# Key-score banks in the query phase, with a new spread of gathered rows over the query, C and V phases

A Trainium2 kernel in raw Bass, reviewed for correctness before it was run.

## The reference

~~~python
import math
import jax, jax.numpy as jnp
from jax import lax
import numpy as np
D_MODEL = 1024
BATCH = 1
SEQ = 1024
DEPTH = 1
HEAD_DIM = 64
POOL_WINDOWS = (2, 4, 8, 16)
POOL_GROUP = 64
POOL_WIDTH = POOL_GROUP * len(POOL_WINDOWS)
ATTN_CONFIGS = ((128, 1), (512, 4), (2048, 16))
HEADS_PER_GROUP = 4
N_ATTN_HEADS = HEADS_PER_GROUP * len(ATTN_CONFIGS)
ATTN_WIDTH = N_ATTN_HEADS * HEAD_DIM
MIX_WIDTH = POOL_WIDTH + ATTN_WIDTH
IN_PROJ_WIDTH = POOL_WIDTH + 3 * ATTN_WIDTH
ATTN_BLOCK = 64
PEER_HEADS = 8
PEER_N_KEYS = 128
PEER_N_EXPERTS = PEER_N_KEYS * PEER_N_KEYS
PEER_HALF = 128
PEER_QUERY_DIM = 2 * PEER_HALF
PEER_TOPK = 16
PEER_CHUNK = 128
RMS_EPS = 1e-6
NEG_INF = -1e30
kernel_name = "hybrid_pool_dilated_alibi_peer_block"
def rms_norm(x, g):
    xf = x.astype(jnp.float32)
    y = xf * lax.rsqrt(jnp.mean(xf * xf, axis=-1, keepdims=True) + RMS_EPS)
    return (y * g.astype(jnp.float32)).astype(x.dtype)
def alibi_slopes():
    return jnp.asarray(2.0 ** (-8.0 * np.arange(1, N_ATTN_HEADS + 1) / N_ATTN_HEADS), dtype=jnp.float32)
def multiscale_pool(p, w_pool, pool_scale):
    B, S, C = p.shape
    pf = p.astype(jnp.float32)
    csum = jnp.concatenate([jnp.zeros((B, 1, C), jnp.float32), jnp.cumsum(pf, axis=1)], axis=1)
    pos = jnp.arange(S)
    outs = []
    for gi, w in enumerate(POOL_WINDOWS):
        sl = slice(gi * POOL_GROUP, (gi + 1) * POOL_GROUP)
        lo = jnp.clip(pos - w // 2, 0, S)
        hi = jnp.clip(pos + w // 2, 0, S)
        cg = csum[..., sl]
        mean = (cg[:, hi] - cg[:, lo]) / (hi - lo).astype(jnp.float32)[None, :, None]
        outs.append(mean - pf[..., sl])
    pooled = jnp.stack(outs, axis=2)
    mixed = jnp.einsum('bsgc,gcd->bsgd', pooled, w_pool.astype(jnp.float32))
    return (mixed.reshape(B, S, C) * pool_scale.astype(jnp.float32)).astype(p.dtype)
def dilated_window_attention(q, k, v, window, dilation, slopes):
    B, S, H, Dh = q.shape
    L = S // dilation
    half = window // (2 * dilation)
    nb = -(-L // ATTN_BLOCK)
    Lp = nb * ATTN_BLOCK
    def to_sub(t):
        return t.reshape(B, L, dilation, H, Dh).transpose(0, 2, 1, 3, 4)
    qs = jnp.pad(to_sub(q), ((0, 0), (0, 0), (0, Lp - L), (0, 0), (0, 0)))
    qb = qs.reshape(B, dilation, nb, ATTN_BLOCK, H, Dh)
    def key_blocks(t):
        ts = jnp.pad(to_sub(t), ((0, 0), (0, 0), (ATTN_BLOCK, Lp - L + ATTN_BLOCK), (0, 0), (0, 0)))
        ts = ts.reshape(B, dilation, nb + 2, ATTN_BLOCK, H, Dh)
        return jnp.concatenate([ts[:, :, :-2], ts[:, :, 1:-1], ts[:, :, 2:]], axis=3)
    kb = key_blocks(k)
    vb = key_blocks(v)
    scale = 1.0 / math.sqrt(Dh)
    scores = jnp.einsum('brnqhc,brnkhc->brnhqk', qb.astype(jnp.float32), kb.astype(jnp.float32)) * scale
    qi = jnp.arange(nb)[:, None] * ATTN_BLOCK + jnp.arange(ATTN_BLOCK)[None, :]
    kj = jnp.arange(nb)[:, None] * ATTN_BLOCK - ATTN_BLOCK + jnp.arange(3 * ATTN_BLOCK)[None, :]
    rel = kj[:, None, :] - qi[:, :, None]
    valid = (jnp.abs(rel) <= half) & (kj[:, None, :] >= 0) & (kj[:, None, :] < L)
    dist = (dilation * jnp.abs(rel)).astype(jnp.float32)
    bias = -slopes[None, :, None, None] * dist[:, None]
    scores = jnp.where(valid[:, None], scores + bias, NEG_INF)
    m = jnp.max(scores, axis=-1, keepdims=True)
    pexp = jnp.exp(scores - m)
    den = jnp.sum(pexp, axis=-1, keepdims=True)
    lse = (m + jnp.log(den))[..., 0]
    o = jnp.einsum('brnhqk,brnkhc->brnqhc', (pexp / den).astype(v.dtype), vb)
    o = o.reshape(B, dilation, Lp, H, Dh)[:, :, :L].transpose(0, 2, 1, 3, 4).reshape(B, S, H, Dh)
    lse = lse.transpose(0, 1, 2, 4, 3).reshape(B, dilation, Lp, H)[:, :, :L]
    lse = lse.transpose(0, 2, 1, 3).reshape(B, S, H)
    return o, lse
def peer_ffn(h, w_q, subkeys, u, v):
    B, S, D = h.shape
    n_chunks = (B * S) // PEER_CHUNK
    hc = h.reshape(n_chunks, PEER_CHUNK, D)
    def chunk(ht):
        q = (ht @ w_q).reshape(PEER_CHUNK, PEER_HEADS, 2, PEER_HALF)
        s = jnp.einsum('thpc,hpnc->thpn', q.astype(jnp.float32), subkeys.astype(jnp.float32))
        sv, si = lax.top_k(s, PEER_TOPK)
        cand_s = sv[:, :, 0, :, None] + sv[:, :, 1, None, :]
        cand_i = si[:, :, 0, :, None] * PEER_N_KEYS + si[:, :, 1, None, :]
        cand_s = cand_s.reshape(PEER_CHUNK, PEER_HEADS, PEER_TOPK * PEER_TOPK)
        cand_i = cand_i.reshape(PEER_CHUNK, PEER_HEADS, PEER_TOPK * PEER_TOPK)
        top_s, top_pos = lax.top_k(cand_s, PEER_TOPK)
        expert = jnp.take_along_axis(cand_i, top_pos, axis=-1)
        gate = jax.nn.softmax(top_s, axis=-1)
        ue = u[expert]
        ve = v[expert]
        act = jax.nn.gelu(jnp.einsum('thkd,td->thk', ue, ht).astype(jnp.float32), approximate=False)
        return jnp.einsum('thk,thkd->td', (gate * act).astype(ht.dtype), ve)
    return lax.map(chunk, hc).reshape(B, S, D)
def setup_inputs(seed: int = 0) -> dict:
    key = jax.random.key(seed)
    ks = jax.random.split(key, 12)
    f32 = jnp.float32
    x = jax.random.normal(ks[0], (BATCH, SEQ, D_MODEL), f32)
    g_mix = 1.0 + 0.02 * jax.random.normal(ks[1], (DEPTH, D_MODEL), f32)
    w_in = jax.random.normal(ks[2], (DEPTH, D_MODEL, IN_PROJ_WIDTH), f32) * D_MODEL ** -0.5
    w_pool = jax.random.normal(ks[3], (DEPTH, len(POOL_WINDOWS), POOL_GROUP, POOL_GROUP), f32) * POOL_GROUP ** -0.5
    pool_scale = 1.0 + 0.02 * jax.random.normal(ks[4], (DEPTH, POOL_WIDTH), f32)
    w_out = jax.random.normal(ks[5], (DEPTH, MIX_WIDTH, D_MODEL), f32) * MIX_WIDTH ** -0.5
    g_ffn = 1.0 + 0.02 * jax.random.normal(ks[6], (DEPTH, D_MODEL), f32)
    w_peer_q = jax.random.normal(ks[7], (DEPTH, D_MODEL, PEER_HEADS * PEER_QUERY_DIM), f32) * D_MODEL ** -0.5
    peer_subkeys = jax.random.normal(ks[8], (DEPTH, PEER_HEADS, 2, PEER_N_KEYS, PEER_HALF), f32) * PEER_HALF ** -0.5
    peer_u = jax.random.normal(ks[9], (DEPTH, PEER_N_EXPERTS, D_MODEL), f32) * D_MODEL ** -0.5
    peer_v = jax.random.normal(ks[10], (DEPTH, PEER_N_EXPERTS, D_MODEL), f32) * PEER_HEADS ** -0.5
    g_final = 1.0 + 0.02 * jax.random.normal(ks[11], (D_MODEL,), f32)
    return {"x": x, "g_mix": g_mix, "w_in": w_in, "w_pool": w_pool, "pool_scale": pool_scale,
            "w_out": w_out, "g_ffn": g_ffn, "w_peer_q": w_peer_q, "peer_subkeys": peer_subkeys,
            "peer_u": peer_u, "peer_v": peer_v, "g_final": g_final}
def reference(x, g_mix, w_in, w_pool, pool_scale, w_out, g_ffn, w_peer_q, peer_subkeys,
              peer_u, peer_v, g_final):
    B, S, D = x.shape
    slopes = alibi_slopes()
    for layer in range(DEPTH):
        h = rms_norm(x, g_mix[layer])
        proj = h @ w_in[layer]
        p = proj[..., :POOL_WIDTH]
        q = proj[..., POOL_WIDTH:POOL_WIDTH + ATTN_WIDTH].reshape(B, S, N_ATTN_HEADS, HEAD_DIM)
        k = proj[..., POOL_WIDTH + ATTN_WIDTH:POOL_WIDTH + 2 * ATTN_WIDTH].reshape(B, S, N_ATTN_HEADS, HEAD_DIM)
        v = proj[..., POOL_WIDTH + 2 * ATTN_WIDTH:].reshape(B, S, N_ATTN_HEADS, HEAD_DIM)
        pool_out = multiscale_pool(p, w_pool[layer], pool_scale[layer])
        outs, lses = [], []
        for gi, (window, dilation) in enumerate(ATTN_CONFIGS):
            hs = slice(gi * HEADS_PER_GROUP, (gi + 1) * HEADS_PER_GROUP)
            o, lse = dilated_window_attention(q[:, :, hs], k[:, :, hs], v[:, :, hs],
                                              window, dilation, slopes[hs])
            outs.append(o)
            lses.append(lse)
        alpha = jax.nn.softmax(jnp.stack(lses, axis=2), axis=2)
        attn = (jnp.stack(outs, axis=2).astype(jnp.float32) * alpha[..., None]).astype(x.dtype)
        attn = attn.reshape(B, S, ATTN_WIDTH)
        mixed = jnp.concatenate([pool_out, attn], axis=-1) @ w_out[layer]
        x = x + mixed
        x = x + peer_ffn(rms_norm(x, g_ffn[layer]), w_peer_q[layer], peer_subkeys[layer],
                         peer_u[layer], peer_v[layer])
    return rms_norm(x, g_final)
_drawn_inputs = setup_inputs
def setup_inputs(seed=0):
    import zlib
    import numpy as np
    out = dict(_drawn_inputs(seed))
    spreads = {}
    factors = {'g_mix': 3.025, 'pool_scale': 9.841, 'g_final': 7.991, 'g_ffn': 8.0}
    for name, (base, spread) in spreads.items():
        noise = np.random.default_rng([zlib.crc32(name.encode()), seed]).standard_normal(out[name].shape)
        drawn = base * np.exp(spread * noise) if base else spread * noise
        out[name] = __import__('jax').numpy.asarray(drawn.astype(out[name].dtype))
    for name, factor in factors.items():
        out[name] = (out[name] * factor).astype(out[name].dtype)
    return out
~~~

## The kernel before

This version passed the check below.

Parts that the change does not touch are left out, as marked.

~~~python
import concourse.bass as bass
from concourse import mybir
from contextlib import ExitStack
F32 = mybir.dt.float32
F32R = mybir.dt.float32r
U32 = mybir.dt.uint32
BF16 = mybir.dt.bfloat16
ALU = mybir.AluOpType
ACT = mybir.ActivationFunctionType
AX = mybir.AxisListType
P = 128
D = 1024
S = 1024
KC = D // P
NT = S // P
HALF = 512
DH = 64
GROUPS = 3
DIL = (1, 4, 16)
NRES = DIL
SPAN = 64
EPS = 1e-6
PH = 8
TOP = 16
NK = 128
FAR = 3.0e38
IN_PIECES = 2 + 6 * GROUPS
OUT_PIECES = KC
Q_PIECES = 2 * PH
W_OUT0 = IN_PIECES
W_Q0 = W_OUT0 + OUT_PIECES
W_U0 = W_Q0 + Q_PIECES
NGT = 3
DT = NT - NGT
DS = DT * P
MH = DS // 2
TT = (3, DT - 3)
TW = 32
STRIPS = DS // TW
PAIRS = STRIPS // 2
BODIES = NK // 2
ROWS = NGT * P
RING = 8
Q_ITEM0 = 12
ITEMS = NK + Q_PIECES
ITEM_BODIES = ITEMS // 2
BODY1 = (Q_ITEM0 + 2 * Q_PIECES) // 2
GATHER_ITEM = 8
EXP_BODY = 39
B0 = 43
ROWS_TURN = 4
C0 = B0 + STRIPS
TURN_AT = ((0, KC - 2), (1, 0), (1, 2))
ROWS_EARLY = 4
ROWS_QUERY = 5
ROWS_TILE = 22
ROWS_Q = 2 * ROWS_EARLY + ROWS_QUERY * Q_PIECES
ROWS_FRONT = ROWS_Q + ROWS_TILE * DT + ROWS_TURN
ROWS_PAIR = 16
ROWS_C = ROWS_FRONT + ROWS_PAIR * PAIRS
ROWS_BODY_C = 7
EARLY = 20
EARLY_TILES = 2
ROW_ITEMS = ROWS + EARLY_TILES * EARLY
ORDER = (0, 1, 2, 3, 5, 6, 7, 4)
GT = 8
NG = NK // GT
VJ = 4
RA = 5
G_PART = 4
G_PARTS = 4
UNIT = 512
KEPT = 3
FIRST = KEPT + 1
UNITS_G = GT // VJ + GT
N_UNITS = UNITS_G * NG
VT = NGT
DR = 8
ROWS_UNIT = (2, 2, 2, 2, 2, 3, 2, 2, 3, 2)
ROWS_UNIT0 = (0, 0, 0, 0, 1, 2, 1, 2, 2, 1)
ROWS_UNIT_LAST = (2, 2, 2, 2, 2, 3, 5, 3, 4, 2)
FIRST_V = ((0,), (1, 2), (3, 4, 5), (6, 7))
AR = 6
VR = 6
LATE_ROWS = VT * P - EARLY_TILES * EARLY
CUT1, CUT2, CUT3 = TOP, TOP + 3 * 8, TOP + 3 * 8 + 4 * 4
CANDS = CUT3 + 8
def query_of(t):
    m = t - Q_ITEM0
    return m // 2 if 0 <= m < 2 * Q_PIECES and m % 2 == 0 else None
def chunk_of(t):
    return t - min(max((t - Q_ITEM0 + 1) // 2, 0), Q_PIECES)
def stores_before(t):
    return sum(1 for k in range(t % 2, t, 2) if query_of(k) is None)
def unit(n):
    g, u = divmod(n, UNITS_G)
    if g == 0 and u < 4:
        u = (u + 2) % 4
    return (g, None, u) if u < 2 else (g, u - 2, None)
def unit_of(g, j):
    return UNITS_G * g + (j if g == 0 and j < 2 else j + 2)
def first_of(g, f):
    return UNITS_G * g + (f + 2 if g == 0 else f)
def rows_added(n):
    g, u = divmod(n, UNITS_G)
    if g == 0:
        return sum(ROWS_UNIT0[:u])
    per_unit = ROWS_UNIT if g + 1 < NG else ROWS_UNIT_LAST
    return sum(ROWS_UNIT0) + sum(ROWS_UNIT) * (min(g, NG) - 1) + (
        sum(per_unit[:u]) if g < NG else sum(ROWS_UNIT_LAST) - sum(ROWS_UNIT))
def early_before(n):
    return max(n - ROWS_C, 0) * EARLY * EARLY_TILES // (ROW_ITEMS - ROWS_C)
def row_item(n):
    k = early_before(n)
    return (n - k, None) if early_before(n + 1) == k else (None, k)
def late_first(t):
    return EARLY if t < EARLY_TILES else 0
LATE = sorted((((c - late_first(t) + 0.5) / (P - late_first(t)), t, c)
               for t in range(VT) for c in range(late_first(t), P)))
def late_row(k):
    return LATE[k][1:]
def late_previous(k):
    return max((m for m in range(k) if LATE[m][1] == LATE[k][1]), default=None)
PAIR_ORDER = (("k", 0), ("k", 1), ("t", 0), ("t", 1), ("t", 2), ("k", 2), ("t", 3), ("k", 3), ("t", 4), ("k", 4),
              ("t", 5), ("t", 6), ("k", 5), ("t", 7), ("k", 6), ("k", 7))
LAST_KEPT = 5
QT = S // 4
WO_EARLY = 3
UNITS = 16
def v_tiles(g):
    if g == 2:
        return [(r * SPAN, SPAN) for r in range(NRES[2])]
    length = S // NRES[g]
    out = []
    for r in range(NRES[g]):
        for x in range(length // P + 1):
            lo, hi = max(x * P - SPAN, 0), min(x * P + SPAN, length)
            out.append((r * length + lo, hi - lo))
    return out
def turned_tiles(g):
    return [(b * P, P) for b in range(NT)] if g == 2 else v_tiles(g)
def window(g, b):
    if g == 2:
# ... lines 144 to 152 left out
def build(nc, x, g_mix, w_in, w_pool, pool_scale, w_out, g_ffn, w_q, subkeys, u, u_rows, v, g_final,
          ident_c, iota_c, bias01_c, bias2_c, sel_c, edge_c, inv_c, out):
    ctx = ExitStack()
    with ctx:
# ... lines 157 to 159 left out
        def sem(name):
            return ctx.enter_context(nc.semaphore(name))
# ... lines 162 to 190 left out
        PADW = S + 16
# ... lines 192 to 244 left out
        bank = [ctx.enter_context(nc.psum_tensor(f"bank{k}", [P, HALF], F32)) for k in range(6)]
        wide = ctx.enter_context(nc.psum_tensor("wide", [P, 2 * HALF], F32))
        bank += [wide[:, 0:HALF], wide[:, HALF:2 * HALF]]
        act_d = nc.dram_tensor("act_d", [NK, P, DS], F32).ap()
        g_d = nc.dram_tensor("g_d", [STRIPS, P, NK, TW], F32).ap()
        x1_d = nc.dram_tensor("x1_d", [NT, P, D], F32).ap()
# ... lines 251 to 292 left out
        sc_done = sem("sc_done")
        sc_free = sem("sc_free")
        r_st = sem("r_st")
        g_e = sem("g_e")
# ... lines 297 to 357 left out
        PJ_IN = banks
        for n in range(Q_PIECES):
            PIECE_BANKS.append(PJ_IN + n + 1)
        PJ_ALL = PIECE_BANKS[-1]
        def parts_by(g, k):
# ... lines 363 to 365 left out
            if k < 12:
                return k + 1
            return 12 + min((k - 11) * (tiles + 2) // 3, tiles)
        def v_turned(g, c):
            return ot[:, 2 * g + c, :]
        FINAL = [FIRST, *range(DT, NT), KEPT, *range(KEPT)]
# ... lines 372 to 375 left out
        def half_width(h):
            return TT[h % 2] * P
        ROW_AT = [n * ROWS_PAIR // 4 for n in range(4 * PAIRS + 1)]
        AL_LESS, AL_ALL = 5, 14
        BC_BANKS = (3, 4, 5, 2)
        BC_AHEAD = 6
# ... lines 382 to 385 left out
        LO_BANKS = 2 * NT
# ... lines 387 to 409 left out
        def _(sp):
# ... lines 411 to 447 left out
            sp.dma_start(sk[:, :, :], subkeys).then_inc(sk_in, 16)
            for n in range(2, Q_PIECES):
                load_piece(W_Q0 + n, wq_d[n])
            def load_item(t):
# ... lines 452 to 458 left out
            load_item(1)
            for t in range(2 * BODY1):
                load_item(t + 2)
                if t:
                    store_item(t - 1)
            with sp.Fori(BODY1, B0) as it:
                for s in range(2):
                    sp.wait_ge(lo_done, it * 2 + (W_U0 + s + 1))
                    sp.dma_start(w_raw[:, s, :], u_d[it * 2 + (2 + s - Q_PIECES)]).then_inc(raw_in[s], 16)
                    sp.wait_ge(act_done, it * 4 + 2 * s)
                    sp.dma_start(act_d[it * 2 + (s - 1 - Q_PIECES)], act_st[:, 1 - s, :]).then_inc(act_out[1 - s], 16)
            def store_strip(st):
                sp.wait_ge(gs_done, 8 * st + 8)
                sp.dma_start(g_d[st], g_st[:, st % 2, :, :]).then_inc(g_out[st % 2], 16)
            for t in range(2 * B0, 2 * C0):
                load_item(t + 2)
                store_item(t - 1)
                if t % 2 == 0 and t > 2 * B0:
                    store_strip(t // 2 - B0 - 1)
                if t == 2 * C0 - 4:
                    sp.wait_ge(xp_done, NGT)
# ... lines 480 to 503 left out
            load_a(sp, AR)
            for g in range(NG):
                for u in range(UNITS_G):
                    n = UNITS_G * g + u
                    if n + AR + 1 < N_UNITS:
                        load_a(sp, n + AR + 1)
                    if g and u < 2:
                        load_g(sp, g, 1, u + 2)
                    elif g + 1 < NG and u == 3:
                        load_first(sp, g + 1)
                    elif g + 1 < NG and 4 <= u < 8:
                        load_g(sp, g + 1, 0, u - 4)
                    elif g + 1 < NG and u >= 8:
                        load_g(sp, g + 1, 1, u - 8)
            sp.wait_ge(vl_done, NK)
            sp.wait_ge(pd_done, unit_of(NG - 1, VJ - 1) + 1)
            for i in range(KEPT):
                sp.dma_start(y[i][:, :], x1_d[i]).then_inc(yk_in, 16)
# ... lines 522 to 528 left out
        def _(pool):
# ... lines 530 to 532 left out
            for n in range(IN_PIECES):
                lower(n, w_lo[:, n % 2, :], w_hi[:, n % 2, :])
            for n in range(OUT_PIECES):
                lower(W_OUT0 + n, wo[n][:, 1, :], wo[n][:, 0, :])
            for n in range(Q_PIECES):
                lower(W_Q0 + n, w_lo[:, n % 2, :], w_hi[:, n % 2, :])
            def lower_u(it, s):
                pool.wait_ge(hi_done, it * 2 + (W_U0 + s + 1))
                nc.gpsimd.tensor_tensor(w_lo[:, s % 2, :], w_raw[:, s % 2, :], w_hi[:, s % 2, :],
                                        ALU.subtract).then_inc(lo_done, 1)
            def gather_u(k):
                if k >= RING:
                    pool.wait_ge(row_used, k - RING + 1)
                r, e = row_item(k)
                if e is None:
                    if r % P == 0:
                        pool.wait_ge(ids_done, r // P + 1)
                    nc.gpsimd.indirect_dma_start(u_row[k % RING][:, :], None, u_rows,
                                                 bass.IndirectOffsetOnAxis(ids[:, r:r + 1], 0)
                                                 ).then_inc(row_in[k % RING], 16)
                else:
                    c = e % EARLY_TILES * P + e // EARLY_TILES
                    nc.gpsimd.indirect_dma_start(u_row[k % RING][:, :], None, v_rows,
                                                 bass.IndirectOffsetOnAxis(ids[:, c:c + 1], 0)
                                                 ).then_inc(row_in[k % RING], 16)
            asked = [0]
            def gathers_u(upto):
                while asked[0] < min(upto, ROW_ITEMS):
                    gather_u(asked[0])
                    asked[0] += 1
            def rows_by(t):
                if t < 2 * BODY1:
                    return min(max(2 * (t - Q_ITEM0), 0), 2 * ROWS_EARLY) + ROWS_QUERY * max(t - Q_ITEM0 - 2, 0) // 2
                return ROWS_Q + (ROWS_FRONT - ROWS_Q) * (t - 2 * BODY1) // (2 * B0 - 2 * BODY1)
            for t in range(2 * B0):
                lower_u(0, t)
                if t == GATHER_ITEM:
                    pool.wait_ge(x1_first, 16)
                    pool.wait_ge(x1_out, 16 * (NT - 1))
                    pool.wait_ge(xp_done, 1)
                if t >= GATHER_ITEM:
                    gathers_u(rows_by(t) + 5)
            for n in range(4 * PAIRS):
                if n:
                    pool.wait_ge(gj_done, 4 * n + 1)
                lower_u(B0 + n // 2, n % 2)
                gathers_u(ROWS_FRONT + RING + ROW_AT[n + 1])
            for n in range(2 * (ITEM_BODIES - C0)):
                lower_u(C0 + n // 2, n % 2)
                gathers_u(ROWS_C + RING - 2 + (n + 1) * ROWS_BODY_C // 2)
            gathers_u(ROW_ITEMS)
            def gather_d(k):
                if k >= DR:
                    pool.wait_ge(yd_done, k - DR + 1)
                t, c = late_row(k)
                c += t * P
                nc.gpsimd.indirect_dma_start(d_row[k % DR][:, :], None, v_rows,
                                             bass.IndirectOffsetOnAxis(ids[:, c:c + 1], 0)).then_inc(d_in[k % DR], 16)
            pool.wait_ge(row_used, ROW_ITEMS)
            for k in range(2):
                pool.wait_ge(g_out[k], 16 * PAIRS)
            for k in range(LATE_ROWS):
                gather_d(k)
        @block.scalar
        def _(act):
            def upper(n, dst):
                act.wait_ge(raw_in[n % 2], 16 * (n // 2 + 1))
                nc.scalar.activation(dst, w_raw[:, n % 2, :], ACT.Copy).then_inc(hi_done, 1)
            def upper_slot(n, m):
                if m >= 2:
                    act.wait_ge(pj_done, PIECE_BANKS[m - 2])
                upper(n, w_hi[:, n % 2, :])
            def norm_stats(k, i):
                norm_squares(k, i)
                norm_root(k, i)
# ... lines 608 to 667 left out
            def projections(g):
# ... lines 669 to 682 left out
                for m in range(4):
# ... lines 684 to 690 left out
                    yield
                for j, (_, rows) in enumerate(turned_tiles(g)):
                    take(vt[g % 2][0:rows, j, :], lambda b: b[0:rows, 0:4 * DH])
                    yield
            for _ in projections(0):
# ... lines 696 to 741 left out
            def take_query(hp):
# ... lines 743 to 746 left out
                take(q2[:, hp % 2, 0:ROWS], lambda b: b[:, 0:ROWS])
            for hp in range(Q_PIECES):
                take_query(hp)
                m = IN_PIECES + hp + 2
                upper_slot(W_Q0 + hp + 2, m)
            def take_item(t):
# ... lines 753 to 756 left out
                elif hp == 0:
                    act.wait_ge(sc_done, Q_PIECES)
                elif hp >= 2:
                    act.wait_ge(sc_done, Q_PIECES + 2 * (hp - 1))
                for hf in range(2):
                    cols = slice(hf * MH, (hf + 1) * MH)
# ... lines 763 to 766 left out
            def gelus(it, s):
                act.wait_ge(act_out[s], it * 16 + 16 * (stores_before(2 * BODY1 + s) - BODY1))
                for hf in range(2):
                    act.wait_ge(m1_done, it * 4 + (2 * s + hf + 1))
# ... lines 771 to 780 left out
            act.wait_ge(x1_out, 16 * (NT - 1))
            for t in range(2 * BODY1):
                take_item(t)
                upper_ahead(0, t)
# ... lines 785 to 878 left out
            def final_squares(n):
# ... lines 880 to 882 left out
                elif i == FIRST:
                    act.wait_ge(y4_done, 2 * NG)
                elif i == KEPT:
                    act.wait_ge(y3_done, 2 * NG)
                else:
                    act.wait_ge(yk_done, 2 * i + 2)
# ... lines 889 to 902 left out
        def _(dve):
            V = nc.vector
# ... lines 905 to 983 left out
            def probs_out(g, k):
# ... lines 985 to 989 left out
                for j, (_, rows) in enumerate(tiles):
                    src = bank[6][0:rows, :].rearrange("p (e j q) -> p e j q", e=2, j=2)[:, :, j, :]
                    dst = pt[0:rows, n % 2, :, :].rearrange("p (e j) q -> p e j q", e=2)[:, :, j, :]
                    ins = V.tensor_copy(dst, src)
                ins.then_inc(pt_ev, 1)
            def attn_out(g, k):
# ... lines 996 to 1001 left out
                else:
                    dst = by_residue(ot[:, 2 * g + c, :], g, b * P // per, P // per, 0, per)
                V.tensor_copy(dst, bank[7][:, 0:P].rearrange("p (r l) -> p r l", l=min(per, P))).then_inc(ot_ev, 1)
            def quarter(kind, g):
                b, c0 = stat_place(kind, g)
# ... lines 1007 to 1030 left out
            for g in range(1, GROUPS):
                dve.wait_ge(st_done, 2 if g < last else 5)
                step(V.tensor_tensor(natural(mn[:, 0, :], g), natural(mn[:, 0, :], g), quarter(0, g), ALU.min),
                     al_st, al)
            for g in range(GROUPS):
# ... lines 1036 to 1082 left out
            def group(instructions):
# ... lines 1084 to 1086 left out
                dve.wait_ge(r_st, rs[0])
            def top_keys(n, hp, b, tiles):
                h, half = hp // 2, hp % 2
                dve.wait_ge(sc_done, n + 1)
# ... lines 1091 to 1094 left out
                rest = [rest_k[:, k, :] for k in each]
                group([V.max(val[k][:, 0:8], src[k]) for k in each])
                group([V.match_replace(rest[k], val[k][:, 0:8], src[k], -FAR) for k in each])
                group([V.max(val[k][:, 8:16], rest[k]) for k in each])
                for k in each:
                    ins = V.max_index(idx[k][:, 0:8], val[k][:, 0:8], src[k])
                ins.then_inc(sc_free, 1)
                for k in each:
                    last = V.max_index(idx[k][:, 8:16], val[k][:, 8:16], rest[k])
                group([last])
            for hp in range(Q_PIECES):
                top_keys(hp, hp, bank[4 + hp % 4], range(DT, NT))
            V.tensor_copy(wide[:, :], xn[DT % 3][:, :]).then_inc(xp_done, 1)
            group([V.memset(ranks[:, 0, 0:1], 0.0),
# ... lines 1109 to 1139 left out
            def gate_rows(t0, t1):
                dve.wait_ge(uh_act, 1 if t0 == 0 else 2)
                V.tensor_tensor(uh[:, t0 * P:t1 * P].rearrange("p (t k) -> p t k", k=P),
                                uh[:, t0 * P:t1 * P].rearrange("p (t k) -> p t k", k=P), gate_g[:, t0:t1, :],
                                ALU.mult).then_inc(uh_gate, 1)
            def best_pairs(t, rows=0):
                one, two = top1[:, t, :, 0, :], top1[:, t, :, 1, :]
                def sums(c0, c1, a0, a1, nb):
# ... lines 1148 to 1151 left out
                group([sums(0, CUT1, 0, 1, TOP), sums(CUT1, CUT2, 1, 4, 8), sums(CUT2, CUT3, 4, 8, 4),
                       sums(CUT3, CANDS, 8, TOP, 1), V.tensor_copy(ix1f[:, :, :, :], ix1[:, t, :, :, :])])
                group([V.max(top2[:, h, 0:8], cand[:, h, :]) for h in range(PH)])
                for r in range(rows):
                    dot_row()
                group([V.match_replace(rest_c[:, h, :], top2[:, h, 0:8], cand[:, h, :], -FAR) for h in range(PH)])
                group([V.max(top2[:, h, 8:16], rest_c[:, h, :]) for h in range(PH)])
                V.tensor_tensor(route[:, 2, t, :].rearrange("p (h k) -> p h k", h=PH), top2[:, :, :],
                                top2[:, :, 0:1].broadcast_to([P, PH, TOP]), ALU.subtract).then_inc(g_ask, 1)
                group([V.max_index(pos[:, 0, h, 0:8], top2[:, h, 0:8], cand[:, h, :]) for h in range(PH)]
                      + [V.max_index(pos[:, 0, h, 8:16], top2[:, h, 8:16], rest_c[:, h, :]) for h in range(PH)])
            def pair_keys(t, rows=0):
                group([V.tensor_scalar(pos[:, 1 + k, :, :], pos[:, 0, :, :], bits, None, ALU.bitwise_and)
                       for k, bits in enumerate((3, 4, 8))]
                      + [V.tensor_tensor(delta[:, :, 1:TOP], ix1f[:, :, 0, 1:TOP], ix1f[:, :, 0, 0:TOP - 1],
                                         ALU.subtract),
                         V.tensor_copy(delta[:, :, 0:1], ix1f[:, :, 0, 0:1]),
                         V.tensor_copy(key_b[:, :, :], ix1f[:, :, 1, :])])
                group([V.tensor_copy(posf[:, :, :, :], pos[:, :, :, :]),
                       V.tensor_copy(place[:, 0, :, :], pos[:, 0, :, :])])
                group([V.scalar_tensor_tensor(out=low_b[:, k, :, :], in0=posf[:, 0, :, :], scalar=float(end),
                                              in1=posf[:, 1 + k, :, :], op0=ALU.is_lt, op1=ALU.mult)
                       for k, end in enumerate((CUT3, CUT2, CUT1))])
                group([V.tensor_tensor(low_b[:, 0, :, :], low_b[:, 0, :, :], low_b[:, 1, :, :], ALU.add)])
                group([V.tensor_tensor(place[:, 1, :, :], low_b[:, 0, :, :], low_b[:, 2, :, :], ALU.add)])
                for half, test, keys in ((0, ALU.is_ge, delta[:, :, :]), (1, ALU.is_equal, key_b[:, :, :])):
                    for r in range(rows if half else 0):
                        dot_row()
                    group([V.tensor_tensor(eq[:, :, :, :], place[:, half, :, :].unsqueeze(3).broadcast_to(shape),
                                           ranks[:, half, :].unsqueeze(1).unsqueeze(1).broadcast_to(shape), test)])
                    group([V.tensor_tensor(eq[:, :, :, :], eq[:, :, :, :],
                                           keys.unsqueeze(2).broadcast_to(shape), ALU.mult)])
                    group([V.tensor_reduce(route[:, half, t, :].rearrange("p (h k) -> p h k", h=PH),
                                           eq[:, :, :, :], AX.X, ALU.add)])
            dve.wait_ge(x1_first, 16)
            dve.wait_ge(x1_out, 16 * (NT - 1))
            for t in range(NGT):
                best_pairs(DT + t)
                pair_keys(DT + t)
                cols = slice(t * P, (t + 1) * P)
                group([V.scalar_tensor_tensor(out=idf[:, cols], in0=route[:, 1, DT + t, :], scalar=float(NK),
                                              in1=route[:, 0, DT + t, :], op0=ALU.mult, op1=ALU.add)])
                V.tensor_copy(ids[:, cols], idf[:, cols]).then_inc(ids_done, 1)
                for r in range(ROWS_EARLY if t else 0):
                    dot_row()
            for hp in range(Q_PIECES):
                for q in range(2):
                    top_keys(Q_PIECES + 2 * hp + q, hp, bank[4 + q], range(TT[0] * q, TT[0] * q + TT[q]))
                    for r in range((ROWS_QUERY + 1 - q) // 2):
                        dot_row()
            assert used[0] == ROWS_Q
            for t in range(DT):
                best_pairs(t, ROWS_TILE // 4)
                for r in range(ROWS_TILE // 2 - ROWS_TILE // 4):
                    dot_row()
                pair_keys(t, ROWS_TILE // 4)
                for r in range(ROWS_TILE // 2 - ROWS_TILE // 4 if t + 1 < DT else 0):
                    dot_row()
            dve.wait_ge(g_e, 1)
            gate = route[:, 2, :, :].rearrange("p t (h k) -> p t h k", h=PH)
            group([V.tensor_reduce(gsum[:, 0, :, :], gate, AX.X, ALU.add)])
            group([V.reciprocal(gsum[:, 1, :, :], gsum[:, 0, :, :])])
            V.tensor_tensor(gate, gate, gsum[:, 1, :, :].unsqueeze(3).broadcast_to([P, NT, PH, TOP]),
                            ALU.mult).then_inc(route_done, 1)
            while used[0] < ROWS_FRONT - ROWS_TURN:
                dot_row()
            dve.wait_ge(route_done, 1)
            group([V.tensor_copy(gate_g[:, :, :], route[:, 2, DT:NT, :])])
            for n in range(6):
                dve.wait_ge(rt_done, n + 1)
                V.tensor_copy(route_t[:, n // 2, n % 2 * TT[0] * P:n % 2 * TT[0] * P + half_width(n)],
                              bank[4 + n % 2][:, 0:half_width(n)]).then_inc(rt_ev, 1)
                if n in (1, 3):
                    dot_row()
            dve.wait_ge(rt_ev, 6)
            for hf in range(2):
                cols = slice(hf * TT[0] * P, hf * TT[0] * P + half_width(hf))
                V.tensor_scalar(gate_n[:, cols], route_t[:, 2, cols], -1.0, None, ALU.mult).then_inc(rt_ev, 1)
            def one_hots(m):
                t = 4 * m
                if m >= 4:
# ... lines 1233 to 1307 left out
            for n in range(N_UNITS):
# ... lines 1309 to 1317 left out
                if n >= RA:
                    g0, j, f = unit(n - RA)
                    if f is None and g0 + 1 < NG:
                        lower_v(g0 + 1, j)
                lower_a(n)
# ... lines 1323 to 1334 left out
            for n, i in enumerate(FINAL):
                if i == KEPT:
                    add_turn(NG - 1)
                elif i < KEPT:
                    if i == 0:
# ... lines 1340 to 1344 left out
        def _(pe):
# ... lines 1346 to 1428 left out
            def turn_v(g, j):
                first, rows = turned_tiles(g)[j]
                b = pj[0]
                early = g == 0 and first + rows <= HALF
                pe.wait_ge(pj_free, max(PJ_VT[g] - 2 * early, b - 3))
                for c in range(2):
                    ins = pe.transpose(bank[b % 4][0:rows, c * P:(c + 1) * P], v_turned(g, c)[:, first:first + rows],
                                       ident[:, :])
                ins.then_inc(pj_done, 1)
# ... lines 1438 to 1446 left out
            def qk(g, k):
# ... lines 1448 to 1454 left out
                for e in range(2):
                    rows = slice(DH * e, DH * e + DH)
                    ins = pe.matmul(bank[score_bank(n) + e][:, 0:w], qt[g % 2][rows, c, b * P:(b + 1) * P],
                                    kt[g % 2][rows, c, k0:k0 + w], start=True, stop=True)
                ins.then_inc(qk_done, 1)
            def turn(g, k):
# ... lines 1461 to 1465 left out
                for e in range(2):
                    for j, (_, rows) in enumerate(tiles):
                        c0 = lo if j == 0 else P
                        ins = pe.transpose(bank[6][0:rows, (2 * e + j) * P:(2 * e + j + 1) * P],
                                           pr[:, n % 2, e, c0:c0 + rows], ident[:, :])
                ins.then_inc(pt_done, 1)
            def pv(g, k):
# ... lines 1473 to 1478 left out
                for e in range(2):
                    for j, (tile, rows) in enumerate(tiles):
                        ins = pe.matmul(bank[7][DH * e:DH * e + DH, 0:P],
                                        vt[g % 2][0:rows, tile, (2 * c + e) * DH:(2 * c + e + 1) * DH],
                                        pt[0:rows, n % 2, 2 * e + j, :], start=(j == 0), stop=(j == len(tiles) - 1))
                ins.then_inc(pv_done, 1)
            for k in range(4):
# ... lines 1486 to 1498 left out
            def turn_stats(kind, g):
                per, steps = S // NRES[g], S // NRES[g] // 4
                runs = min(P, steps)
                nq = max(min(P, per) // runs, 1)
                b_, c0 = stat_place(kind, g)
                pick = ident[:, :].rearrange("p (r q l) -> p q r l", q=nq, l=runs)
                for b in range(NT):
                    t0 = b * P % per
                    for q in range(nq):
                        Q = t0 // steps + q
# ... lines 1509 to 1517 left out
            for n in range(GROUPS * UNITS):
                g, k = n // UNITS, n % UNITS
                turn(g, k)
                while asked < min(n + (3 if n + 1 >= (GROUPS - 1) * UNITS else 2), GROUPS * UNITS):
                    if asked % UNITS == 0:
                        pe.wait_ge(pj_free, PJ_G[asked // UNITS])
# ... lines 1524 to 1568 left out
            for k in range(2, KC):
                pe.wait_ge(mx_lo, 2 * k + 2)
                pe.wait_ge(lo_done, W_OUT0 + k + 1)
                out_block(0, k)
                for n in range(BC_AHEAD + 2 * (k - 2), min(BC_AHEAD + 2 * (k - 1), 4 * GROUPS)):
                    spread(n)
            pe.wait_ge(bc_mul, 4 * GROUPS)
# ... lines 1576 to 1584 left out
            def project_gathered(hp):
# ... lines 1586 to 1595 left out
                pj[0] = b + 1
            def key_scores(n, hp, b, m0, m):
                for t in range(m0, m0 + m):
                    ins = pe.matmul(b[:, (t - m0) * NK:(t - m0 + 1) * NK], q2[:, hp % 2, t * P:(t + 1) * P],
                                    sk[:, hp, :], start=True, stop=True)
                ins.then_inc(sc_done, 1)
            def gathered_scores(hp):
                pe.wait_ge(pj_free, PJ_IN + hp + 1)
                if hp >= 4:
                    pe.wait_ge(sc_free, hp - 3)
                key_scores(hp, hp, bank[4 + hp % 4], 0, NGT)
            pe.wait_ge(hl_done, LO_BANKS + 2 * (NT - 1))
            pe.wait_ge(x1_done, 2 * NT)
            project_gathered(0)
            norm_turn(1, NT - 1)
            project_gathered(1)
            pe.wait_ge(hl_done, 2 * LO_BANKS)
            pe.wait_ge(sk_in, 16)
            for hp in range(2, Q_PIECES):
                gathered_scores(hp - 2)
                project_gathered(hp)
            for hp in (Q_PIECES - 2, Q_PIECES - 1):
                gathered_scores(hp)
            def chunk(it, s, first, between=None):
                pe.wait_ge(lo_done, it * 2 + (W_U0 + s + 1))
                if first:
                    pe.wait_ge(pj_free, PJ_ALL)
                else:
                    pe.wait_ge(act_done, it * 4 + (2 * s - 2))
                s %= 2
                both_halves(w_hi[:, s, :], w_lo[:, s, :], [bank[2 * s], bank[2 * s + 1]], m1_done, MH, between)
            for t in range(2 * BODY1):
                chunk(0, t, t < 2)
                hp = query_of(t - 1)
                if hp is not None:
                    pe.wait_ge(act_done, 2 * t)
                    for q in range(2):
                        pe.wait_ge(sc_free, Q_PIECES + 2 * (hp - 1) + q + 1 if hp else Q_PIECES)
                        key_scores(Q_PIECES + 2 * hp + q, hp, bank[4 + q], TT[0] * q, TT[q])
            with pe.Fori(BODY1, B0 - 1) as it:
                for s in range(2):
                    chunk(it, s, False)
            def turn_route(table):
                if table == 0:
                    pe.wait_ge(route_done, 1)
                for n in (2 * table, 2 * table + 1):
                    if n >= 2:
                        pe.wait_ge(rt_ev, n - 1)
                    for q in range(TT[n % 2]):
                        ins = pe.transpose(bank[4 + n % 2][:, q * P:(q + 1) * P],
                                           route[:, table, TT[0] * (n % 2) + q, :], ident[:, :])
                    ins.then_inc(rt_done, 1)
            def turn_in(s):
                def between(k):
                    if (s, k) in TURN_AT:
                        turn_route(TURN_AT.index((s, k)))
                return between
            for s in range(2):
                chunk(B0 - 1, s, False, turn_in(s))
            def gates(it, s2, n, first):
                pe.wait_ge(oh_done, it * 16 + (8 * s2 + n + 1))
                pe.wait_ge(gj_done, it * 16 + (8 * s2 + n + 1))
                pe.wait_ge(gk_done, it * 16 + (8 * s2 + n + 1))
                if not (first and n < 2):
                    pe.wait_ge(gs_done, it * 16 + (8 * s2 + n - 1))
                for k in range(4):
                    ins = pe.matmul(bank[4 + n % 2][:, k * NK:(k + 1) * NK], is_i[n % 4][:, k, :],
                                    gate_j[n % 4][:, k, :], start=True, stop=True)
                ins.then_inc(gp_done, 1)
            def strip(it, s2, first):
                for s in range(2):
                    def between(k):
                        if k % 2 == 0:
                            gates(it, s2, 4 * s + k // 2, first)
                    chunk(it * 2 + (B0 + s2), s, False, between)
            pe.wait_ge(rt_ev, 6)
            strip(0, 0, True)
# ... lines 1673 to 1679 left out
            PARTS = ((a_hi, v_hi), (a_hi, v_lo), (a_lo, v_hi))
# ... lines 1681 to 1708 left out
            def group(g, like):
# ... lines 1710 to 1715 left out
                for n, (kind, j) in enumerate(order):
                    last = j not in [m for _, m in order[n + 1:]]
                    if kind == "t":
                        turn_tile(g, like, j, turn_done if j == GT - 1 else pair_done if last else None)
                    elif like < NG - 1 or j < LAST_KEPT:
                        kept_tiles(g, like, j, done=pair_done if last else None)
            pe.wait_ge(act_done, 2 * ITEMS)
            pe.wait_ge(gs_done, 16 * PAIRS)
            pe.wait_ge(row_used, ROW_ITEMS)
            group(0, 0)
            with pe.Fori(1, NG - 1) as it:
                group(it, 1)
            group(NG - 1, NG - 1)
            for q in range(KEPT):
                for j in range(LAST_KEPT, GT):
                    kept_tiles(NG - 1, NG - 1, j, (q,), kept_done if j == GT - 1 else None)
def kernel(x, g_mix, w_in, w_pool, pool_scale, w_out, g_ffn, w_peer_q, peer_subkeys, peer_u, peer_v, g_final):
    import numpy as np
# ... lines 1734 to 1749 left out
    ins = {
# ... lines 1751 to 1756 left out
        "g_ffn": arr(g_ffn),
        "w_q": arr(np.asarray(w_peer_q)[0].reshape(KC, P, Q_PIECES, P).transpose(2, 1, 0, 3)).reshape(Q_PIECES, P, 1024),
        "subkeys": arr(np.asarray(peer_subkeys)[0].reshape(Q_PIECES, NK, P).transpose(2, 0, 1)),
        "u": arr(np.asarray(peer_u)[0].reshape(NK, NK, KC, P).transpose(1, 3, 2, 0)).reshape(NK, P, 1024),
        "u_rows": arr(np.asarray(peer_u)[0].reshape(NK, NK, D).transpose(1, 0, 2)).reshape(NK * NK, D),
# ... lines 1762 to 1779 left out
    for g, w in enumerate((2, 4, 8, 16)):
        rows = slice(DH * (g % 2), DH * (g % 2) + DH)
        n = np.clip(t + w // 2, 0, S) - np.clip(t - w // 2, 0, S)
        edge[rows, g // 2, :] = (1.0 / n).astype(np.float32)
        inv[rows, g // 2] = 1.0 / w
    ins |= {"ident_c": np.eye(P, dtype=np.float32),
            "iota_c": np.ascontiguousarray(np.broadcast_to(np.arange(P, dtype=np.float32), (P, P))),
            "bias01_c": arr(bias01), "bias2_c": arr(bias2), "sel_c": sel, "edge_c": edge, "inv_c": inv}
    nc = bacc.Bacc("TRN2", target_bir_lowering=False, num_devices=1)
    aps = {n: nc.dram_tensor(f"in_{n}", a.shape, mybir.dt.from_np(a.dtype), kind="ExternalInput").ap()
           for n, a in ins.items()}
    out = nc.dram_tensor("out", (1, S, D), F32, kind="ExternalOutput").ap()
# ... lines 1792 to 1795 left out
~~~

## The change

The change lets TensorE run one query piece further ahead of VectorE's top-k. Key scores of odd query pieces go to a second pair of PSUM banks, and the `sc_free` wait is relaxed by one piece. The time gained goes to a sixth gathered `u` row per query piece, which leaves room for 24 early `v` rows per tile instead of 20. The row budgets of the C bodies and the V units, and GpSimd's gather schedule, are rebalanced to match.

~~~diff
--- before.py
+++ after.py
@@ -51,16 +51,16 @@
 ROWS_TURN = 4
 C0 = B0 + STRIPS
 TURN_AT = ((0, KC - 2), (1, 0), (1, 2))
 ROWS_EARLY = 4
-ROWS_QUERY = 5
+ROWS_QUERY = 6
 ROWS_TILE = 22
 ROWS_Q = 2 * ROWS_EARLY + ROWS_QUERY * Q_PIECES
 ROWS_FRONT = ROWS_Q + ROWS_TILE * DT + ROWS_TURN
 ROWS_PAIR = 16
 ROWS_C = ROWS_FRONT + ROWS_PAIR * PAIRS
-ROWS_BODY_C = 7
-EARLY = 20
+ROWS_BODY_C = 6
+EARLY = 24
 EARLY_TILES = 2
 ROW_ITEMS = ROWS + EARLY_TILES * EARLY
 ORDER = (0, 1, 2, 3, 5, 6, 7, 4)
 GT = 8
@@ -77,9 +77,11 @@
 VT = NGT
 DR = 8
 ROWS_UNIT = (2, 2, 2, 2, 2, 3, 2, 2, 3, 2)
 ROWS_UNIT0 = (0, 0, 0, 0, 1, 2, 1, 2, 2, 1)
+ROWS_UNIT_FULL = (2, 2, 2, 2, 2, 3, 2, 2, 2, 2)
 ROWS_UNIT_LAST = (2, 2, 2, 2, 2, 3, 5, 3, 4, 2)
+FULL_GROUPS = 8
 FIRST_V = ((0,), (1, 2), (3, 4, 5), (6, 7))
 AR = 6
 VR = 6
 LATE_ROWS = VT * P - EARLY_TILES * EARLY
@@ -102,13 +104,10 @@
 def first_of(g, f):
     return UNITS_G * g + (f + 2 if g == 0 else f)
 def rows_added(n):
     g, u = divmod(n, UNITS_G)
-    if g == 0:
-        return sum(ROWS_UNIT0[:u])
-    per_unit = ROWS_UNIT if g + 1 < NG else ROWS_UNIT_LAST
-    return sum(ROWS_UNIT0) + sum(ROWS_UNIT) * (min(g, NG) - 1) + (
-        sum(per_unit[:u]) if g < NG else sum(ROWS_UNIT_LAST) - sum(ROWS_UNIT))
+    by_group = [ROWS_UNIT0, *[ROWS_UNIT_FULL] * FULL_GROUPS, *[ROWS_UNIT] * (NG - FULL_GROUPS - 2), ROWS_UNIT_LAST]
+    return sum(sum(rows) for rows in by_group[:g]) + (sum(by_group[g][:u]) if u else 0)
 def early_before(n):
     return max(n - ROWS_C, 0) * EARLY * EARLY_TILES // (ROW_ITEMS - ROWS_C)
 def row_item(n):
     k = early_before(n)
@@ -562,17 +561,18 @@
                     asked[0] += 1
             def rows_by(t):
                 if t < 2 * BODY1:
                     return min(max(2 * (t - Q_ITEM0), 0), 2 * ROWS_EARLY) + ROWS_QUERY * max(t - Q_ITEM0 - 2, 0) // 2
-                return ROWS_Q + (ROWS_FRONT - ROWS_Q) * (t - 2 * BODY1) // (2 * B0 - 2 * BODY1)
+                behind = max(5 - 2 * (t - 2 * BODY1), 0)
+                return ROWS_Q + (ROWS_FRONT - ROWS_Q) * (t - 2 * BODY1) // (2 * B0 - 2 * BODY1) - behind
             for t in range(2 * B0):
                 lower_u(0, t)
                 if t == GATHER_ITEM:
                     pool.wait_ge(x1_first, 16)
                     pool.wait_ge(x1_out, 16 * (NT - 1))
                     pool.wait_ge(xp_done, 1)
                 if t >= GATHER_ITEM:
-                    gathers_u(rows_by(t) + 5)
+                    gathers_u(rows_by(t) + min(2 + t - GATHER_ITEM, 5))
             for n in range(4 * PAIRS):
                 if n:
                     pool.wait_ge(gj_done, 4 * n + 1)
                 lower_u(B0 + n // 2, n % 2)
@@ -1195,9 +1195,9 @@
                 for r in range(ROWS_EARLY if t else 0):
                     dot_row()
             for hp in range(Q_PIECES):
                 for q in range(2):
-                    top_keys(Q_PIECES + 2 * hp + q, hp, bank[4 + q], range(TT[0] * q, TT[0] * q + TT[q]))
+                    top_keys(Q_PIECES + 2 * hp + q, hp, bank[4 + 2 * (hp % 2) + q], range(TT[0] * q, TT[0] * q + TT[q]))
                     for r in range((ROWS_QUERY + 1 - q) // 2):
                         dot_row()
             assert used[0] == ROWS_Q
             for t in range(DT):
@@ -1629,10 +1629,10 @@
                 hp = query_of(t - 1)
                 if hp is not None:
                     pe.wait_ge(act_done, 2 * t)
                     for q in range(2):
-                        pe.wait_ge(sc_free, Q_PIECES + 2 * (hp - 1) + q + 1 if hp else Q_PIECES)
-                        key_scores(Q_PIECES + 2 * hp + q, hp, bank[4 + q], TT[0] * q, TT[q])
+                        pe.wait_ge(sc_free, Q_PIECES + 2 * (hp - 2) + q + 1 if hp >= 2 else Q_PIECES)
+                        key_scores(Q_PIECES + 2 * hp + q, hp, bank[4 + 2 * (hp % 2) + q], TT[0] * q, TT[q])
             with pe.Fori(BODY1, B0 - 1) as it:
                 for s in range(2):
                     chunk(it, s, False)
             def turn_route(table):
~~~

## The check

The check is the build for the chip, then a run in the instruction-level simulator with its race detector on. The run must end, and the outputs must be finite and agree with the reference within bounds. The ways it can end:

A. it passes
B. a data race: two accesses to the same memory (SBUF, PSUM or DRAM) that nothing orders, a PSUM bank conflict among them
C. a semaphore race: a wait that different increments can meet, or an increment or clear that is not ordered with a wait and can change what the wait sees
D. deadlock or hang: instructions wait on each other for ever, whether the build finds the cycle, the simulator stops, or the run times out
E. NaN or inf turns up in an output or on the way
F. wrong values: finite, but they differ from the reference by more than the check allows
G. a read of memory that was never written or still holds another tile's data, or an access out of bounds
H. the build refuses the kernel: no space, an operand or instruction that the hardware rules do not allow, or a check of the builder such as low-precision accumulation
I. the chip stops the program with an error

## The review, before the run

**PSUM banks 6 and 7 (least trust).** The build ends its bank list with `bank += [wide[:, 0:HALF], wide[:, HALF:2 * HALF]]`, so banks 6 and 7 are the two halves of `wide`. The new expression `bank[4 + 2 * (hp % 2) + q]` gives banks 4 and 5 for even `hp`, and banks 6 and 7 for odd `hp`.

Before the query loop, VectorE runs `V.tensor_copy(wide[:, :], xn[DT % 3][:, :]).then_inc(xp_done, 1)`. The body of `dot_row` is not shown, but what surrounds it says that `wide` holds the normalised rows of the current gathered tile:
- The copy is made for `NGT` tiles, since SP waits `xp_done, NGT`.
- GpSimd starts gathering `u` rows only after `xp_done, 1`.
- TensorE waits `row_used, ROW_ITEMS` before `group(0, 0)`.
- From the copy to the end of the rows, the old `key_scores`, `turn_route` and `gates` use only banks 4 and 5, while `chunk` uses 0 to 3.

Rows 0 to 103 are consumed by the end of the query phase. All belong to tile 0, so `wide` must keep the first copy throughout.

**Order between the writer and the readers.** For `hp = 1` (t = 15), TensorE waits for `lo_done`, `act_done >= 30` and `sc_free >= 16`. That last value is reached by the sixteen earlier gathered-tile `top_keys` calls. GpSimd's `xp_done` wait at t = 8, followed by `lo_done`, does order the copy into `wide` before this matmul.

Nothing comparable orders the `dot_row` reads. GpSimd's ring wait `row_used >= k - RING + 1` covers only a few old rows: at t = 14 its highest row is k = 8, which needs one used row. The remaining early rows and the rows after `top_keys` of `hp = 0` can run while TensorE writes bank 6 or 7.

For `hp = 3`, q = 0, the wait is `sc_free >= 19`. That is signalled inside `top_keys`, before the three `dot_row` calls that follow it. The `dot_row` calls after those three read `wide` with no order against the new matmul. This is a TensorE write against a VectorE read in the same bank and partitions, which the Trainium skill's PSUM page calls a collision. Even without overlap in time, key scores would replace 384 columns of bank 6 and 256 of bank 7, so later dot products would be wrong.

**The score handoff itself is sound.** With two pairs, `hp` reuses the banks of `hp - 2`. The wait `Q_PIECES + 2 * (hp - 2) + q + 1` is exactly that release. `top_keys` reads the same banks. ScalarE's `q2` reuse wait, `Q_PIECES + 2 * (hp - 1)`, still covers both scores of `hp - 2`.

**Row counts.**
- Each query piece consumes (6+1)//2 + (6+0)//2 = 6 rows. `ROWS_Q` = 8 + 96 = 104, so the assert holds.
- `ROWS_FRONT` = 104 + 110 + 4 = 218 and `ROWS_C` = 378. `ROW_ITEMS` = 384 + 48 = 432, and nine C bodies of 6 rows give the missing 54.
- Late rows: 9 + 8·21 + 6·22 + 27 = 336 = 384 − 48.
- `rows_added(N_UNITS)` has u = 0, so it does not index past the list. A larger argument would fail, but no visible line makes such a call.

**Deadlock.** At t = 13 + 2H, GpSimd asks up to row 10 + 6H and needs about 2 + 6H used. The score pieces that can already run let VectorE reach 14 + 6H. TensorE blocked on piece `hp` needs VectorE past about 6hp − 1 rows, and GpSimd has asked 10 + 6hp. At t = 44 the new `behind` still asks 104, enough for the whole query phase. At t = 85 it asks 220, which needs 212 used, and VectorE reaches 214 before its wait on `route_done`. No cycle found.

**Startup gathers.** `min(2 + t - GATHER_ITEM, 5)` only delays requests; `ids_done` still guards each tile. Shapes and dtypes do not change, and three key blocks of 128 fill at most 384 of 512 columns.

The race detector should object at the first odd query piece, before any output is compared.

Chances: A 4%, B 87%, C 1%, D 2%, E 0.5%, F 3%, G 1%, H 1%, I 0.5%.

Forecast: B.

## The result

The version failed with a data race.

~~~text
PsumBankConflict: PSUM bank conflict (core 0): PE WRITE(wide) and the earlier DVE READ(wide) both use PSUM bank 6, partitions 0-31, and nothing orders them: the earlier instruction is DVE instruction #970 and engine PE is only synchronized with DVE instructions through #869. Two engines may not access one 2048-byte PSUM bank within the same 32-partition quadrant at the same time, reads included and whether or not their bytes overlap (here partitions 0-127 on DVE and 0-127 on PE): the bank is one single-ported RAM per partition and the hardware does not arbitrate. On trn2 the NEFF runs to completion and NRT reports TRAINIUM_NC_ERROR_TYPE_PSUM_COLLISION (NRT_EXEC_COMPLETED_WITH_ERR, code 1004), a colliding read can return corrupted data and a colliding Activation or DVE write is mostly dropped; measured for every pairing of a PE write, an Activation read or write and a DVE read or write in one block, clean across quadrants and across banks. Order the two with a semaphore wait, or put them on different banks. (neuron-cc's scheduler fences such pairs, in a pass concourse does not run; Tile serializes the accesses to each PSUM bank.)
Prior Instruction I-9655 : DVE TENSOR_TENSOR_REDUCE wait:S[row_in2]>=32 out=[dt.float32@u_row2_123_set:[[1024, 128], [1, 1024]], dt.float32@uh_119_set+10:[[384, 128], [1, 1]]] in=[dt.float32@wide_set:[[1024, 128], [1, 1024]], dt.float32@u_row2_123_set:[[1024, 128], [1, 1024]], 0, 1] isa_opcode=174 verify=True op_name=TENSOR_TENSOR_REDUCE rd1_en=True subdim=0 shape=CustomDveShape.TTSS imm2=0.0 row=2 perf_max=0 stateful=False 
Current Instruction I-18646 :  PE Matmult wait:S[sc_free]>=16 out=[dt.float32@wide_set:[[1024, 128], [1, 128]]] in=[dt.float32@sk_97_set+128:[[2048, 128], [1, 128]], dt.float32@q2_98_set+640:[[1280, 128], [1, 128]]] start_tensor_calc=True stop_tensor_calc=True tile_size=(128, 128) tile_position=(0, 0) 
~~~

## The repair

A later version passed the same check. Against the failing version:

~~~diff
--- before.py
+++ after.py
@@ -46,26 +46,26 @@
 ITEM_BODIES = ITEMS // 2
 BODY1 = (Q_ITEM0 + 2 * Q_PIECES) // 2
 GATHER_ITEM = 8
 EXP_BODY = 39
 B0 = 43
 ROWS_TURN = 4
 C0 = B0 + STRIPS
 TURN_AT = ((0, KC - 2), (1, 0), (1, 2))
 ROWS_EARLY = 4
-ROWS_QUERY = 6
+QUERY_ROWS = (2, 4) + (6,) * (Q_PIECES - 2)
 ROWS_TILE = 22
-ROWS_Q = 2 * ROWS_EARLY + ROWS_QUERY * Q_PIECES
+ROWS_Q = 2 * ROWS_EARLY + sum(QUERY_ROWS)
 ROWS_FRONT = ROWS_Q + ROWS_TILE * DT + ROWS_TURN
 ROWS_PAIR = 16
 ROWS_C = ROWS_FRONT + ROWS_PAIR * PAIRS
 ROWS_BODY_C = 6
-EARLY = 24
+EARLY = 22
 EARLY_TILES = 2
 ROW_ITEMS = ROWS + EARLY_TILES * EARLY
 ORDER = (0, 1, 2, 3, 5, 6, 7, 4)
 GT = 8
 NG = NK // GT
 VJ = 4
 RA = 5
 G_PART = 4
 G_PARTS = 4
@@ -74,19 +74,19 @@
 FIRST = KEPT + 1
 UNITS_G = GT // VJ + GT
 N_UNITS = UNITS_G * NG
 VT = NGT
 DR = 8
 ROWS_UNIT = (2, 2, 2, 2, 2, 3, 2, 2, 3, 2)
 ROWS_UNIT0 = (0, 0, 0, 0, 1, 2, 1, 2, 2, 1)
 ROWS_UNIT_FULL = (2, 2, 2, 2, 2, 3, 2, 2, 2, 2)
 ROWS_UNIT_LAST = (2, 2, 2, 2, 2, 3, 5, 3, 4, 2)
-FULL_GROUPS = 8
+FULL_GROUPS = 4
 FIRST_V = ((0,), (1, 2), (3, 4, 5), (6, 7))
 AR = 6
 VR = 6
 LATE_ROWS = VT * P - EARLY_TILES * EARLY
 CUT1, CUT2, CUT3 = TOP, TOP + 3 * 8, TOP + 3 * 8 + 4 * 4
 CANDS = CUT3 + 8
 def query_of(t):
     m = t - Q_ITEM0
     return m // 2 if 0 <= m < 2 * Q_PIECES and m % 2 == 0 else None
@@ -555,19 +555,21 @@
                                                  bass.IndirectOffsetOnAxis(ids[:, c:c + 1], 0)
                                                  ).then_inc(row_in[k % RING], 16)
             asked = [0]
             def gathers_u(upto):
                 while asked[0] < min(upto, ROW_ITEMS):
                     gather_u(asked[0])
                     asked[0] += 1
             def rows_by(t):
                 if t < 2 * BODY1:
-                    return min(max(2 * (t - Q_ITEM0), 0), 2 * ROWS_EARLY) + ROWS_QUERY * max(t - Q_ITEM0 - 2, 0) // 2
+                    hp, part = divmod(max(t - Q_ITEM0 - 2, 0), 2)
+                    return (min(max(2 * (t - Q_ITEM0), 0), 2 * ROWS_EARLY) + sum(QUERY_ROWS[:hp])
+                            + part * QUERY_ROWS[hp] // 2)
                 behind = max(5 - 2 * (t - 2 * BODY1), 0)
                 return ROWS_Q + (ROWS_FRONT - ROWS_Q) * (t - 2 * BODY1) // (2 * B0 - 2 * BODY1) - behind
             for t in range(2 * B0):
                 lower_u(0, t)
                 if t == GATHER_ITEM:
                     pool.wait_ge(x1_first, 16)
                     pool.wait_ge(x1_out, 16 * (NT - 1))
                     pool.wait_ge(xp_done, 1)
                 if t >= GATHER_ITEM:
@@ -1190,20 +1192,20 @@
                 pair_keys(DT + t)
                 cols = slice(t * P, (t + 1) * P)
                 group([V.scalar_tensor_tensor(out=idf[:, cols], in0=route[:, 1, DT + t, :], scalar=float(NK),
                                               in1=route[:, 0, DT + t, :], op0=ALU.mult, op1=ALU.add)])
                 V.tensor_copy(ids[:, cols], idf[:, cols]).then_inc(ids_done, 1)
                 for r in range(ROWS_EARLY if t else 0):
                     dot_row()
             for hp in range(Q_PIECES):
                 for q in range(2):
-                    top_keys(Q_PIECES + 2 * hp + q, hp, bank[4 + 2 * (hp % 2) + q], range(TT[0] * q, TT[0] * q + TT[q]))
-                    for r in range((ROWS_QUERY + 1 - q) // 2):
+                    top_keys(Q_PIECES + 2 * hp + q, hp, bank[4 + q], range(TT[0] * q, TT[0] * q + TT[q]))
+                    for r in range((QUERY_ROWS[hp] + 1 - q) // 2):
                         dot_row()
             assert used[0] == ROWS_Q
             for t in range(DT):
                 best_pairs(t, ROWS_TILE // 4)
                 for r in range(ROWS_TILE // 2 - ROWS_TILE // 4):
                     dot_row()
                 pair_keys(t, ROWS_TILE // 4)
                 for r in range(ROWS_TILE // 2 - ROWS_TILE // 4 if t + 1 < DT else 0):
                     dot_row()
@@ -1624,20 +1626,20 @@
                     pe.wait_ge(act_done, it * 4 + (2 * s - 2))
                 s %= 2
                 both_halves(w_hi[:, s, :], w_lo[:, s, :], [bank[2 * s], bank[2 * s + 1]], m1_done, MH, between)
             for t in range(2 * BODY1):
                 chunk(0, t, t < 2)
                 hp = query_of(t - 1)
                 if hp is not None:
                     pe.wait_ge(act_done, 2 * t)
                     for q in range(2):
-                        pe.wait_ge(sc_free, Q_PIECES + 2 * (hp - 2) + q + 1 if hp >= 2 else Q_PIECES)
-                        key_scores(Q_PIECES + 2 * hp + q, hp, bank[4 + 2 * (hp % 2) + q], TT[0] * q, TT[q])
+                        pe.wait_ge(sc_free, Q_PIECES + 2 * (hp - 1) + q + 1 if hp else Q_PIECES)
+                        key_scores(Q_PIECES + 2 * hp + q, hp, bank[4 + q], TT[0] * q, TT[q])
             with pe.Fori(BODY1, B0 - 1) as it:
                 for s in range(2):
                     chunk(it, s, False)
             def turn_route(table):
                 if table == 0:
                     pe.wait_ge(route_done, 1)
                 for n in (2 * table, 2 * table + 1):
                     if n >= 2:
                         pe.wait_ge(rt_ev, n - 1)
~~~

## Which parts matter

Each of these was run through the same check:

- only the part of the repair at lines 62 to 62 (from `EARLY = 24`) of the failing version: was refused by the build ("AssertionError:  /   line 1792, in kernel: build(nc, out=out, **aps) /   line 902, in build: @block.vector")
- only the part of the repair at lines 83 to 83 (from `FULL_GROUPS = 8`) of the failing version: was refused by the build ("IndexError: list index out of range /   line 902, in build: @block.vector /   line 1330, in _: add_row(k)")
- only the part of the repair at lines 1633 to 1634 (from `pe.wait_ge(sc_free, Q_PIECES + 2 * (hp - 2) + q + 1 if hp >= 2 else Q_`) of the failing version: gave wrong values ("output 0 (1, 1024, 1024): relative error 3.163e-01 (under 2e-2 is asked for); farthest at (0, 147, 598): 7.26473331451416 for -14.745805740356445")
- the repair without its part at lines 62 to 62 (from `EARLY = 24`) of the failing version: was refused by the build ("IndexError: list index out of range /   line 904, in build: @block.vector /   line 1332, in _: add_row(k)")
- the repair without its part at lines 83 to 83 (from `FULL_GROUPS = 8`) of the failing version: was refused by the build ("AssertionError:  /   line 1794, in kernel: build(nc, out=out, **aps) /   line 904, in build: @block.vector")
- the repair without its part at lines 1633 to 1634 (from `pe.wait_ge(sc_free, Q_PIECES + 2 * (hp - 2) + q + 1 if hp >= 2 else Q_`) of the failing version: failed with a data race, as before

## Why

**The cause.** The build sets `bank += [wide[:, 0:HALF], wide[:, HALF:2 * HALF]]`, so `bank[4 + 2 * (hp % 2) + q]` is bank 4 or 5 for an even piece and one half of `wide` for an odd piece. `wide` is not free in the query phase. VectorE filled it with `V.tensor_copy(wide[:, :], xn[DT % 3][:, :])`, and each row dot product reads all of it. The message shows this read: `in=[dt.float32@wide_set:[[1024, 128], [1, 1024]], ...]`.

**The two instructions.**
- The matmul reads `sk_97_set+128`, which is `sk[:, 1, :]`, so `hp` is 1. It reads `q2_98_set+640`, the second slot from tile 0. It writes `wide` from column 0, which is bank 6, so `q` is 0. This is the first odd piece, issued at t = 15.
- The VectorE read writes `uh_119_set+10` from `u_row2` after `S[row_in2]>=32`. Ring slot 2, second fill, is row 10. The early loop uses 8 rows, so rows 8, 9 and 10 follow `top_keys` of piece 0, q = 0. Row 10 is the third of them.

**Why nothing orders them.** The new wait is `... if hp >= 2 else Q_PIECES`, so piece 1 waits `sc_free >= 16`, the same value as piece 0. The sixteen gathered-tile `top_keys` calls already reach it. GpSimd's ring wait leads TensorE past an old row only: before `lo_done` for item 15 it asks up to k = 8, which needs `row_used >= 1`. The message agrees: TensorE is synchronized with VectorE through #869, and the read is #970.

A later wait on the same banks would not be a repair. Rows 0 to 103 all fall in tile 0, and the first copy must stay in `wide` for them. Scores would overwrite 384 columns of bank 6 and 256 of bank 7.

**What the repair does.** Two places carry it:
- The `key_scores` lines go back to `bank[4 + q]` with the wait on `hp - 1`. The repair without this part fails with the same race, so it is necessary. With this part alone the race is gone, but the values are wrong (relative error 3.163e-01).
- `top_keys` goes back to `bank[4 + q]`. That explains the wrong values: with only the TensorE part reverted, VectorE still takes odd pieces' scores from `wide`, which holds normalised rows.

Together they remove the second use of `wide`. This is a cure, and it gives up the extra pair of banks. The smallest repair the evidence supports is these two places with the new row counts kept. It was not run as a unit.

**What is unrelated.** `EARLY` and `FULL_GROUPS` have to agree with each other.
- Failing version: 9 + 8·21 + 6·22 + 27 = 336 = 384 − 48.
- Repair: 9 + 4·21 + 10·22 + 27 = 340 = 384 − 44.

Changing either alone gives the assertion (336 rows scheduled against 340) or the IndexError (340 against 336). `QUERY_ROWS` and the new `rows_by` thin out the first two pieces. The run with only the TensorE part reverted kept six rows per piece and ended, so these changes are not needed against a hang. Why they were made, and what they do to speed, is not settled.

## On a chip

It would do harm on a chip. By the Trainium skill's PSUM page, a TensorE write and a VectorE read in one bank and quadrant at once end the run with status 1004, and colliding reads can return wrong data. Even without overlap in time, the code has key scores replace normalised rows that later dot products still read; no chip run is shown.

## The review in hindsight

The review was right. The deciding step was to look up what banks 6 and 7 are and find them aliased to `wide`. It then asked who still reads `wide` after `xp_done`, instead of checking only the score handoff, which is sound by itself. It named the first odd piece at t = 15, the wait `sc_free >= 16`, and "the rows after `top_keys` of `hp = 0`". The message reports exactly that pair, with row 10 as the reader.

There is one real flaw, in the deadlock paragraph. "At t = 13 + 2H, GpSimd asks up to row 10 + 6H" holds only from H = 2. From `rows_by` plus 5, the figure is 7 at H = 0 and 14 at H = 1, because the early term `min(max(2 * (t - Q_ITEM0), 0), 2 * ROWS_EARLY)` is still rising. The start of the query phase was therefore not really checked. The run with only the TensorE lines reverted used the same gather schedule under a stricter `sc_free` wait and ended, so no hang was hidden there.

## What to carry to other kernels

When an index into a list of PSUM banks is widened, look up what each newly reached entry is; it may be a slice of a tensor that holds live data. Then list every reader of that tensor, because a semaphore that frees the score banks need not cover another reader. When two engines use the same bank expression, change writer and reader together: reverting only the writer here removed the race and gave wrong values.
